# A change to a kernel

A Trainium2 kernel in raw Bass. Each change is traced through the code before it is run; then its result is given, and at the end why.

## The inputs

From the reference program:

~~~python
D_MODEL = 1024
BATCH = 1
SEQ = 256
DEPTH = 2
DEC_BATCH = 8
DEC_SEQ = 8
PAST_LEN = 1024
PAGE_SIZE = 128
D_MIX = D_MODEL
D_A = D_MIX // 2
H_A = 4
DV_A = D_A // H_A
DQK_A = DV_A // 2
D_B = D_MIX - D_A
H_B = 4
DK_B = D_B // H_B
DV_B = D_B // H_B
CONV_W = 4
CHUNK = 64
Q_BLOCK = 128
D_FF = 2816
N_EXPERTS = 8
TOP_K = 2
D_FF_E = 2816
ALPHA = (2 * DEPTH) ** 0.25
BETA_INIT = (8 * DEPTH) ** -0.25
LN_EPS = 1e-5
N_DENSE = (DEPTH + 1) // 2
N_MOE = DEPTH // 2
A_Q = 2 * H_A * DQK_A
A_K = 2 * H_A * DQK_A
A_V = H_A * DV_A
B_QKV = 3 * D_B
B_BETA = H_B
B_DECAY = H_B
B_GATE = D_B
D_IN = A_Q + A_K + A_V + B_QKV + B_BETA + B_DECAY + B_GATE
SPLIT_IDX = (A_Q, A_Q + A_K, A_Q + A_K + A_V, A_Q + A_K + A_V + B_QKV,
             A_Q + A_K + A_V + B_QKV + B_BETA, A_Q + A_K + A_V + B_QKV + B_BETA + B_DECAY)
kernel_name = 'hymba_diffattn_gdn_deepnorm_adaln_step'
~~~

The reference program's inputs, by name, type and shape:

~~~text
x_prompt: float32 [1, 256, 1024]
x_sample: float32 [8, 8, 1024]
cache_k: float32 [2, 80, 128, 4, 128]
cache_v: float32 [2, 80, 128, 4, 128]
state_conv: float32 [2, 8, 3, 1536]
state_delta: float32 [2, 8, 4, 128, 128]
page_table: int32 [8, 8]
c_prompt: float32 [1, 1024]
c_sample: float32 [8, 1024]
w_in: float32 [2, 1024, 3592]
w_out: float32 [2, 1024, 1024]
lam_params: float32 [2, 4, 64]
subln_a: float32 [2, 128]
conv_w: float32 [2, 4, 1536]
a_log: float32 [2, 4]
dt_bias: float32 [2, 4]
norm_b: float32 [2, 128]
ada_w: float32 [2, 1024, 6144]
ada_b: float32 [2, 6144]
ln1_g: float32 [2, 1024]
ln1_b: float32 [2, 1024]
ln2_g: float32 [2, 1024]
ln2_b: float32 [2, 1024]
dense_w_up: float32 [1, 1024, 5632]
dense_w_down: float32 [1, 2816, 1024]
moe_router: float32 [1, 1024, 8]
moe_router_b: float32 [1, 8]
moe_w_up: float32 [1, 8, 1024, 5632]
moe_w_down: float32 [1, 8, 2816, 1024]
~~~

## The kernel

This version passes the check below. Parts that the changes do not touch are left out, as marked.

~~~python
from contextlib import ExitStack
import math
import numpy as np
import concourse.bass as bass
from concourse import mybir
ALU = mybir.AluOpType
ACT = mybir.ActivationFunctionType
AX = mybir.AxisListType
F32 = mybir.dt.float32
I32 = mybir.dt.int32
P = 128
D = 1024
KT = D // P
# ... lines 14 to 16 left out
NS = NSEQ * DSEQ
NTOK = SEQ + NS
DEPTH = 2
# ... lines 20 to 27 left out
NE = 8
# ... lines 29 to 31 left out
ALPHA = (2 * DEPTH) ** 0.25
LN_EPS = 1e-5
NEG = -1e30
LAM_INIT = [0.8 - 0.6 * math.exp(-0.3 * l) for l in range(DEPTH)]
SLOPE = [2.0 ** (-8.0 * (h + 1) / H) for h in range(H)]
LEVELS = [1, 2, 4, 8, 16, 32, 64]
TILES = [(0, 128), (128, 128), (256, 64)]
RING = 6
CH = 256
ADA_W = 2 * D
ADA_LATE = 2 * KT
WIN_COLS = [0, 256, 512, 768] + [1536 + 256 * j for j in range(6)] + [3080, 3336]
N_WIN = len(WIN_COLS)
N_VO = [6 + ADA_LATE + KT, 6 + ADA_LATE]
UP = FF // CH
DN_ROWS = [(0, 8), (8, 8), (16, 6)]
MLP_CH = 2 * UP + 4 * len(DN_ROWS)
MLP_POS = 36
POS_WIN = [KT, KT + N_WIN + N_VO[0] + MLP_POS]
POS_VO = [p + N_WIN for p in POS_WIN]
POS_MLP = [p + n for p, n in zip(POS_VO, N_VO)]
POS_ADA = [p + 2 for p in POS_VO]
POS_NEXT = POS_ADA[0] + ADA_LATE
POS_WO = [p - 4 for p in POS_MLP]
C_ID, C_TRI, C_TRIS, C_SAME, C_LEV = 0, 128, 256, 320, 384
C_SEQM = C_LEV + 7 * 128
C_LOW = C_SEQM + 8
C_ROW = C_LOW + 64
C_IOTA = C_ROW + 3
C_GRP = C_IOTA + NTOK
# ... lines 62 to 68 stand in the diff
BGROUPS = [(512 * c, 512) for c in range(5)] + [(2560, 256)]
STAGES = [(0, 5, 6), (1, 4, 7), (2, 3)]
N_ST = len(STAGES)
ST_POS = [0, 108, 216]
XN = 512
BLOCKS = XN // P
LAYOUTS = [[((0, 224), (224, 32), (256, 32)), ((0, 320), (320, 32), (352, 32)),
            ((0, 224), (320, 128), (224, 96)), ((0, 320), (320, 96), (416, 96))],
           [((0, 224), (256, 64), (224, 32)), ((0, 320), (320, 64), (384, 32)), ((0, 224), (320, 128), (224, 96))],
           [((0, 96), (96, 96)), ((0, 128), (128, 128)), ((0, 224), (224, 160))]]
PARTS = [[(64, 2, 0, 0), (32, 4, 64, 64)], [(64, 2, 128, 0), (32, 4, 96, 64)]]
TALL = [[(0, 128, 0), (128, 96, 2)], [(0, 32, 0), (32, 128, 2)]]
SIDE = 36
def up_turn(x, j):
    return 6 * (j // 2) + j % 2 if x == 0 else 6 * (j // 4) + 2 + j % 4
def down_turn(x, d):
    return 72 + up_turn(x, d)
def columns(segments):
    return max(c0 + n for c0, n in segments)
def blocks_of(segments):
    n = columns(segments)
    return [min(P, n - b) for b in range(0, n, P)]
def groups_of(n):
    return P // n if n in (32, 64) else 1
def row_pieces(c0, n):
    reach = {0: 128, 32: 32, 64: 64, 96: 32}
    out, at = [], 0
    while at < n:
        d = (c0 + at) % P
        m = min(reach[d], reach[at % P], n - at)
        out.append(((c0 + at) // P, d, at, m))
        at += m
    return out
def constant_tables():
    c = np.zeros((P, NC), np.float32)
    j, i = np.arange(P)[:, None], np.arange(P)[None, :]
    c[:, C_ID:C_ID + P] = j == i
    c[:, C_TRI:C_TRI + P] = j <= i
    js, is_ = j[:NS], i[:, :NS]
    c[:NS, C_TRIS:C_TRIS + NS] = (js <= is_) & (js // DSEQ == is_ // DSEQ)
    c[:NS, C_SAME:C_SAME + NS] = js // DSEQ == is_ // DSEQ
    for n, s in enumerate(LEVELS):
        c[:, C_LEV + n * P:C_LEV + (n + 1) * P] = (i // (2 * s) == j // (2 * s)) & (i % (2 * s) >= s) & (j % (2 * s) < s)
    c[:NS, C_SEQM:C_SEQM + 8] = np.arange(NS)[:, None] // DSEQ == np.arange(8)[None, :]
    e, f = np.arange(8)[:, None], np.arange(8)[None, :]
    c[:, C_LOW:C_LOW + 64] = (f < e).astype(np.float32).reshape(1, 64)
    row = np.arange(P)
    rh, ra, rm, rt = row // 32, (row // 16) % 2, (row // 8) % 2, row % 8
    c[:, C_ROW] = [SLOPE[h] for h in rh]
    c[:, C_ROW + 1] = rm == 0
    c[:, C_ROW + 2] = rm == 1
    c[:, C_GRP:C_GRP + 9] = (row % 32)[:, None] == np.arange(9)[None, :]
    for a in range(2):
# ... lines 122 to 128 stand in the diff
        dp[:, qt] = np.where(q >= k, k - q, NEG)
    ds = (np.arange(PAST)[None, :] - (PAST + rt[:, None])).astype(np.float32)
    dn = np.full((P, NPAIR, NS), NEG, np.float32)
    for i in range(NPAIR):
        for u in range(NS):
            seen = (2 * i + ra == u // DSEQ) & (u % DSEQ <= rt)
            dn[:, i, u] = np.where(seen, u % DSEQ - rt, NEG)
    return c, dp.reshape(P, 2 * SEQ), ds, dn.reshape(P, NPAIR * NS)
REGION = 12544
ARENA = 3 * 512 + 4 * P + 2 * SEQ + PAST + NPAIR * NS + DEPTH * 256 + 12 * 27 + 3 * 512
class Chain:
    def __init__(self, eng, sem):
        self.eng, self.sem, self.n, self.extra, self.start = eng, sem, 0, 0, 0
    def __call__(self, ins):
        self.n += 1
        ins.then_inc(self.sem, 1)
        self.eng.wait_ge(self.sem, self.extra + self.n)
    def loop(self, reg, per):
        self.extra, self.start = reg * per, self.n
    def done(self, per, times):
        assert self.n - self.start == per, (self.n - self.start, per)
        self.extra, self.n = 0, self.start + per * times
def trunk_kernel(nc, x_p, x_s, cache_k, cache_v, st_conv, st_delta, ptab, c_p, c_s, w_in, w_out, lam_p,
                 subln, conv_w, a_log, dt_bias, norm_b, ada_w, ada_b, ln1_g, ln1_b, ln2_g, ln2_b,
                 dw_up, dw_dn, m_r, m_rb, mw_up, mw_dn, t_c, t_dp, t_ds, t_dn,
                 y_p, y_s, k_p, v_p, cv_p, dl_p, k_s, v_s, cv_s, dl_s):
    with ExitStack() as ctx:
# ... lines 156 to 159 left out
        ps = ctx.enter_context(nc.psum_tensor("ps", [P, 8, 512], F32))
# ... lines 161 to 173 left out
        mod = sb("mod", [P, DEPTH, 48, 9])
# ... lines 175 to 185 left out
        lamb = piece(DEPTH * 256).rearrange("p (l n) -> p l n", l=DEPTH)
# ... lines 187 to 190 left out
        C = sb("C", [P, NC])
# ... lines 192 to 196 left out
        wba = sb("wba", [P, DEPTH * KT + 3, 8])
        wr = sb("wr", [P, KT + 3, NE])
        small = sb("small", [P, 128])
        route = sb("route", [P, 3, 3, NE + 1])
        cls = sb("cls", [P, NE], I32)
        order = sb("order", [P, NE], I32)
        lamw = sb("lamw", [P, 8])
        lamc = sb("lamc", [P, DEPTH, 2])
        adt = sb("adt", [P, 2, DEPTH, H])
        brb = sb("brb", [P, NE])
        pt_sb = sb("pt_sb", [1, NSEQ * NPG], I32)
        rowb = mixT[:, :, :].rearrange("p k t -> p (k t)")[0:27, 0:3 * 512]
        ctmp = sb("ctmp", [P, 2, NTOK])
# ... lines 210 to 231 left out
        Gb1, bbs1, DT, LT, QK1, X1, PP1, XT1, qd1, rT, rr, vn, kd1, s2, oG, sG = [g4() for _ in range(16)]
# ... lines 233 to 239 left out
        Gb0, bbs0, QK0, XT0, kd0, LM0, X0, PP0 = [g4() for _ in range(8)]
# ... lines 241 to 248 left out
        hrow = cut(3 * D).rearrange("p (a n) -> p a n", a=3)
# ... lines 250 to 252 left out
        Sel, SelG = [cut(3 * XN).rearrange("p (a t) -> p a t", a=3) for _ in range(2)]
# ... lines 254 to 258 left out
        silS, ffr = [piece(512) for _ in range(2)]
# ... lines 260 to 265 left out
        ident = C[:, C_ID:C_ID + P]
        tri = C[:, C_TRI:C_TRI + P]
# ... lines 268 to 293 left out
        s_narc = sem("narrow_products")
# ... lines 295 to 333 left out
        s_sO = sem("s_out")
# ... lines 335 to 374 left out
        s_hr = sem("h_rows")
        s_sel = sem("experts_chosen")
        s_pos = sem("slots_counted")
        s_route = sem("routing_ready")
# ... lines 379 to 395 left out
        s_fa = sem("expert_summed")
# ... lines 397 to 400 left out
        s_out = sem("outputs_stored")
# ... lines 402 to 422 left out
        def by_code(eng, i, code):
            c = eng.value_load(cls[0:1, i:i + 1], min_val=0, max_val=8)
# ... lines 425 to 437 left out
        def tables(sp):
# ... lines 439 to 441 left out
            ld(C[:], t_c)
            ld(xrow[:, 0:2, :], x_p[0].rearrange("(a p) n -> p a n", p=P))
            ld(xrow[0:NS, 2, :], x_s.rearrange("s t n -> (s t) n"))
            for l in range(DEPTH):
                ld(lamb[:, l, :], lam_p[l:l + 1].rearrange("o a b -> o (a b)").to_broadcast([P, 256]))
# ... lines 447 to 454 left out
        def late_tables(sp):
# ... lines 456 to 461 left out
            for l in range(DEPTH):
                ld_late(wba[:, l * KT:(l + 1) * KT, :], w_in[l][:, 3072:3080].rearrange("(k p) n -> p k n", p=P))
                ld_late(adt[:, 0, l, :], a_log[l:l + 1, :].to_broadcast([P, H]))
                ld_late(adt[:, 1, l, :], dt_bias[l:l + 1, :].to_broadcast([P, H]))
            ld_late(wr[:, 0:KT, :], m_r[0].rearrange("(k p) n -> p k n", p=P))
            ld_late(brb[:], m_rb[0:1, :].to_broadcast([P, NE]))
        N_TABLES, N_LATE = 16 * 15, 16 * 11
        @block.sync
        def _(sp):
# ... lines 471 to 497 left out
            for l in range(DEPTH):
# ... lines 499 to 516 left out
                else:
                    sp.wait_ge(s_mB, 3 * l)
                    sp.wait_ge(s_out, 16 * 8 * l)
# ... lines 520 to 535 left out
                else:
                    sp.wait_ge(s_route, 1)
                    for i, ranks in enumerate(STAGES):
                        ids = [sp.value_load(order[0:1, r:r + 1], min_val=0, max_val=NE - 1) for r in ranks]
# ... lines 540 to 573 left out
        def _(pool):
# ... lines 575 to 582 left out
            nc.gpsimd.memset(wba[:, DEPTH * KT:, :], 0.0).then_inc(s_ones, 1)
            nc.gpsimd.memset(wr[:, KT:, :], 0.0).then_inc(s_ones, 1)
            pool.wait_ge(s_pt, 16)
            def store(dst, src):
                pool.dma_start(dst, src).then_inc(s_out, 16)
            for l in range(DEPTH):
                if l > 0:
                    pool.wait_ge(s_mB, 3 * l)
                    pool.wait_ge(s_out, 16 * 8 * l)
# ... lines 592 to 595 left out
                        if not isinstance(s, int) or s > 0 or l > 0:
                            pool.wait_ge(s_kt, 64 * l + s * NPG + p - 7)
                        if isinstance(s, int) and s == 0 and p == 4:
                            pool.wait_ge(s_va, 2 * (l + 1))
                        pool.dma_start(key_slot(p), cache_k[l, bass.ds(pg, 1)].rearrange("o k h d -> (o k) (h d)")
                                       ).then_inc(s_kf[p], 16)
                pages(0)
                with pool.Fori(1, NSEQ) as s:
                    pages(s)
                numbers = [pool.value_load(pt_sb[0:1, bass.ds((NSEQ - 1) * NPG + p, 1)], min_val=0, max_val=NPOOL - 1) for p in range(NPG)]
                for p, pg in enumerate(numbers):
                    pool.wait_ge(s_kt, 64 * l + 57 + p)
                    pool.dma_start(key_slot(p), cache_v[l, bass.ds(pg, 1)].rearrange("o k h d -> (o k) (h d)")).then_inc(s_kf[p], 16)
                pool.wait_ge(s_va, 2 * (l + 1))
                store(v_p[l, 0].rearrange("(a p) h d -> p a (h d)", p=P), va[:, 0:2, :])
                store(v_s[l].rearrange("s t h d -> (s t) (h d)"), va[0:NS, 2, :])
                pool.wait_ge(s_kst, l + 1)
                store(k_p[l, 0].rearrange("(a p) h d -> p a (h d)", p=P), kst[:, 0:2, :])
                store(k_s[l].rearrange("s t h d -> (s t) (h d)"), kst[0:NS, 2, :])
                pool.wait_ge(s_tailc, l + 1)
                store(cv_p[l, 0], rowb[0:3, :])
                store(cv_s[l].rearrange("s r n -> (s r) n"), rowb[3:27, :])
                pool.wait_ge(s_gSc, 34 * l + 1)
                pool.dma_start(Ss, st_delta[l].rearrange("s h k v -> k s h v")).then_inc(s_S0, 16)
                pool.wait_ge(s_gSc, 34 * l + 2)
                store(dl_p[l, 0].rearrange("h k v -> k h v"), Sp[:])
                pool.wait_ge(s_gSc, 34 * l + 34)
# ... lines 623 to 628 stand in the diff
            pool.wait_ge(s_out, 16 * 18)
        @block.tensor
        def _(pe):
            mm, tr = nc.tensor.matmul, nc.tensor.transpose
            def ln_mean(n, ks):
                for k in ks:
                    pe.wait_ge(s_lnin, KT * n + k + 1)
                    m = mm(ps[:, 0, 0:NTOK], mean1[:], xT[:, k, :], start=(k == 0), stop=(k == KT - 1))
                    if k == KT - 1:
                        m.then_inc(s_mean, 1)
            def ln(n, k0=0):
                ln_mean(n, range(k0, KT))
                for k in range(KT):
                    if k % 2 == 0:
                        pe.wait_ge(s_sq, 4 * n + k // 2 + 1)
                    m = mm(ps[:, 1, 0:NTOK], mean1[:], sq[:, k, :], start=(k == 0), stop=(k == KT - 1))
                m.then_inc(s_mean, 1)
            def take(pos, e=0):
                pe.wait_ge(*full(pos, e))
                return chunk(pos)
            def fill(n, b):
                for _ in range(n):
                    mm(ps[:, b, 0:P], onesm[:], mean1[:], start=True, stop=True)
            def two_tiles(w, b, rhs, n=NTOK, nk=KT, first=True, last=True):
                for o in range(2):
                    for k in range(nk):
                        m = mm(ps[:, b + o, 0:n], w[:, k, o * P:(o + 1) * P], rhs[:, k, 0:n],
# ... lines 656 to 663 left out
            def narrow_rows(n, b):
                pe.wait_ge(s_narc, n + 1)
                for t, (c0, nt) in enumerate(TILES):
                    m = mm(ps[0:nt, b, 8 * t:8 * t + 8], lnv[:, c0:c0 + nt], C[:, C_GRP:C_GRP + 8], start=True, stop=True)
                return m
            def h_ready(m):
                fill(14, 3)
# ... lines 671 to 697 left out
            def pack(segs, i):
                N = columns(segs)
                pe.wait_ge(s_prep, i + 1)
                for k in range(KT):
                    pe.wait_ge(s_fa, KT * i + k + 1)
                    for t in range(3):
                        m = mm(ps[:, k, 0:N], hrow[:, t, k * P:(k + 1) * P], Sel[:, t, 0:N], start=(t == 0), stop=(t == 2))
# ... lines 705 to 734 left out
            def small_up(segs, j, i):
                g, j = j // 8, j % 24
                c0, M = segs[1 + g // 3]
                G = groups_of(M)
# ... lines 739 to 774 left out
            def turn_small(segs, g, i):
                G = groups_of(segs[1 + g // 3][1])
# ... lines 777 to 804 left out
            def down_small(segs, d, i):
                e, d = d // 12, d % 12
                M = segs[1 + e][1]
                G = groups_of(M)
# ... lines 809 to 880 left out
            def two_experts(segs, i):
                n_act, n_dve = 2 * i, 3 * i
                pack(segs, i)
                for x in range(2):
                    c0, n = segs[x]
                    for j in range(24):
# ... lines 887 to 900 left out
                        for kk in range(2):
# ... lines 902 to 904 left out
                            if n == 96:
                                for M, G, t0, _ in PARTS[x]:
# ... lines 907 to 918 left out
                    for d in range(12):
# ... lines 920 to 929 left out
                        for ff_ in range(nf):
                            f = f0 + ff_
                            if n == 96:
                                for M, G, _, o in PARTS[x]:
# ... lines 934 to 952 left out
            fill(24, 7)
# ... lines 954 to 984 left out
            for l in range(DEPTH):
# ... lines 986 to 1025 left out
                for b in range(4):
# ... lines 1027 to 1031 left out
                    if b == 3:
                        fill(2, 3)
                    for o in range(2):
                        m = mm(ps[:, 6 - 2 * (b % 2) + o, 0:NTOK], onesm[:], ctmp[:, o, :], start=True, stop=True)
                    m.then_inc(s_l2s, 1)
                units = [(h, qt) for h in range(H) for qt in range(2)]
                def scores(u):
                    h, qt = units[u]
                    nk = P * (qt + 1)
                    if u == 0:
                        fill(8, 3)
# ... lines 1043 to 1134 left out
                def turn_out(i):
                    g = NPAIR * l + i
                    for a in range(2):
                        pe.wait_ge(s_ob, 2 * g + a + 1)
                        m = mm(ps[:, 6, 32 * a:32 * (a + 1)], ob[:, a, :], C[:, C_PAIR + 32 * a:C_PAIR + 32 * (a + 1)],
# ... lines 1140 to 1168 left out
                fill(12, 7)
                pe.wait_ge(s_bt, l + 1)
                pe.wait_ge(s_l2d, 4 * (l + 1))
                def prepare(T):
# ... lines 1173 to 1178 left out
                    for h in range(H):
                        mm(ps[:, 1, h * P:h * P + nt], gcol[:, h:h + 1].to_broadcast([nt, P]), triT, start=True, stop=True)
                    for h in range(H):
                        m = mm(ps[:, 2, h * P:h * P + nt], bcol[:, h:h + 1].to_broadcast([nt, P]), ident[0:nt, 0:nt],
# ... lines 1183 to 1193 left out
                def levels(tiles):
                    nt, w = P, len(tiles)
                    for v in range(7):
                        for x, T in enumerate(tiles):
                            i0 = 17 * l + w * v + x
                            LM_, X_ = c3(PREP[T][8], nt), c3(PREP[T][9], nt)
                            if v == 0:
                                X_ = ident.rearrange("p (o t) -> p o t", o=1).to_broadcast([P, H, P])
                                if x == 1:
                                    fill(16, 7)
# ... lines 1204 to 1211 left out
                        if 1 <= v <= H:
# ... lines 1213 to 1216 left out
                            mm(ps[:, 4 + g % 2, 0:NTOK], onesm[:], ctmp[:, g % 2, :], start=True, stop=True).then_inc(s_os, 1)
# ... lines 1218 to 1231 left out
                def sample_gates():
                    triT, same = C[0:NS, C_TRIS:C_TRIS + NS], C[0:NS, C_SAME:C_SAME + NS]
                    mm(ps[0:NS, 5, 0:4], triT, small[0:NS, 32:36], start=True, stop=True)
                    mm(ps[0:NS, 5, 4:8], same, small[0:NS, 32:36], start=True, stop=True)
                    for h in range(H):
                        mm(half(0, h, P), small[0:NS, 32 + h:33 + h].to_broadcast([NS, P]), triT, start=True, stop=True)
                    for h in range(H):
                        m = mm(half(0, H + h, P), small[0:NS, 44 + h:45 + h].to_broadcast([NS, P]), ident[0:NS, 0:NS], start=True, stop=True)
# ... lines 1240 to 1250 left out
                def sample_level(v, which):
                    i0, i1 = 17 * l + 14 + v, 14 * l + 12 + v - 1
                    LM_, X_, XT_, PP_ = [c3(PREP[2][i], NS)[0:NS] for i in (8, 9, 3, 10)]
                    if which == 1:
                        if v == 0:
                            X_ = ident.rearrange("p (o t) -> p o t", o=1).to_broadcast([P, H, P])[0:NS, :, 0:NS]
# ... lines 1257 to 1307 left out
                def meanwhile(ks, n):
# ... lines 1309 to 1311 left out
                    if l or not ks:
                        fill(n, 6)
                def all_outputs():
# ... lines 1315 to 1348 left out
                    for h in range(H):
                        for b in range(2):
                            m = mm(ps[:, 3, h * P + 64 * b:h * P + 64 * b + 64], Rsb[:, 512 * b + h * P:512 * b + (h + 1) * P],
                                   C[:, C_KQ:C_KQ + 64], start=True, stop=True)
# ... lines 1353 to 1359 left out
                    fill(2, 1)
# ... lines 1361 to 1379 left out
                fill(20, 7)
# ... lines 1381 to 1386 left out
                fill(10, 0)
                pe.wait_ge(s_mB, 3 * (l + 1))
                pe.wait_ge(s_mA, H * (l + 1))
                for c in range(4):
                    if c == 1:
                        pe.wait_ge(s_gSc, 34 * l + 34)
                    w = take(POS_WO[l] + c)
                    two_tiles(w, 2 * c, mixT).then_inc(s_chunk, 1)
                    if c:
                        ln_mean(4 * l + 1, (2 * c - 2, 2 * c - 1))
                ln(4 * l + 1, 6)
                ln(4 * l + 2)
                h_ready(2 * l + 1)
                if l == 0:
                    dense()
                else:
                    narrow(wr, 7)
                    narrow_rows(DEPTH, 6).then_inc(s_rt, 1)
                    for t, (c0, nt) in enumerate(TILES):
                        for k in range(KT):
                            m = tr(ps[0:nt, 2 * t + k // 4, (k % 4) * P:(k % 4 + 1) * P], hT[:, k, c0:c0 + nt], ident)
                    m.then_inc(s_hrT, 1)
                    pe.wait_ge(s_sel, 1)
                    for t, (c0, nt) in enumerate(TILES):
                        for u in range(t + 1):
                            nu = TILES[u][1]
                            mm(ps[0:nt, 7, 8 * t:8 * t + 8], onesm[0:nu, 0:nt] if u < t else tri[0:nt, 0:nt], route[0:nu, 0, u, 0:NE],
                               start=(u == 0), stop=(u == t))
# ... lines 1415 to 1420 stand in the diff
                        by_code(pe, i, lambda segs: (three_experts if i < 2 else two_experts)(segs, i))
                ln(4 * l + 3, 6 if l == 0 else 0)
            pe.wait_ge(s_lnin, KT * 8 + KT)
            for t, (c0, nt) in enumerate(TILES):
                for k in range(KT):
                    m = tr(ps[0:nt, 2 * t + k // 4, (k % 4) * P:(k % 4 + 1) * P], xT[:, k, c0:c0 + nt], ident)
                m.then_inc(s_yT, 1)
        @block.scalar
        def _(act):
            A = nc.scalar.activation
            link = Chain(act, s_ca)
            def ln_exp_table():
                nc.scalar.preload_act_table_set("natural_log_exp_and_others")
            def ln_stats(n):
                for p in range(4):
                    act.wait_ge(s_xc, 4 * n + p + 1)
                    A(sq[:, 2 * p:2 * p + 2, :], xc[:, 2 * p:2 * p + 2, :], ACT.Square).then_inc(s_sq, 1)
                act.wait_ge(s_mean, 2 * n + 2)
                link(A(lnv[:], ps[:, 1, 0:NTOK], ACT.Ln, bias=cols[:, 0:1]))
                A(rstd[:, 0, :], lnv[:], ACT.Exp, scale=-0.5).then_inc(s_rstd, 1)
            def ln_mod(n, l, half):
                if n > 0:
                    ln_stats(n)
                act.wait_ge(*mods(l, half))
                for k in range(KT):
                    act.wait_ge(s_xn, 4 * n + k // 2 + 1)
                    A(hT[:, k, 0:SEQ], xc[:, k, 0:SEQ], ACT.Identity, scale=mod[:, l, 24 * half + 8 + k, 0:1],
# ... lines 1448 to 1474 left out
            for l in range(DEPTH):
# ... lines 1476 to 1484 left out
                def conv_silu(f):
                    act.wait_ge(s_conv, 12 * l + f + 1)
                    A(pB[:, f, 0:NTOK], ctmp[:, f % 2, :], ACT.Silu).then_inc(s_csil, 1)
# ... lines 1488 to 1508 left out
                for b in range(5):
                    if b < 4:
                        if b >= 1:
                            act.wait_ge(s_l2s, 4 * l + b)
                        A(ctmp[:], pB[:, 2 * b:2 * b + 2, 0:NTOK], ACT.Square).then_inc(s_l2q, 1)
# ... lines 1514 to 1602 left out
                def square_out(h):
                    if h >= 2:
                        act.wait_ge(s_os, H * l + h - 1)
                    A(ctmp[:, h % 2, :], oA[:, h, :], ACT.Square).then_inc(s_oq, 1)
# ... lines 1607 to 1611 left out
                def decays(T):
# ... lines 1613 to 1615 left out
                    G = c3(ps[:, 1, :], nt) if T < 2 else ps[:, 0, 0:256].rearrange("p (h t) -> p h t", h=H)
# ... lines 1617 to 1738 left out
                def silu_small(segs, g, i):
                    M = segs[1 + g // 3][1]
# ... lines 1741 to 1750 left out
                def turn_small(segs, g, i):
                    M = segs[1 + g // 3][1]
# ... lines 1753 to 1783 left out
                def two_experts(segs, i):
                    pack(segs, i)
                    for x in range(2):
# ... lines 1787 to 1807 left out
                        if n == 96:
                            M, G, t0, _ = PARTS[x][0]
# ... lines 1810 to 1825 left out
                act.wait_ge(s_out, 16 * (8 * l + 6))
                if l == 0:
                    silu(POS_MLP[0], 0, 0, NTOK, True)
                else:
                    act.wait_ge(s_out, 16 * 8 * DEPTH)
                    act.wait_ge(s_hrT, 1)
                    for t, (c0, nt) in enumerate(TILES):
                        A(hrow[0:nt, t, :].rearrange("p (a n) -> p a n", a=2), ps[0:nt, 2 * t:2 * t + 2, :], ACT.Copy).then_inc(s_hr, 1)
                    act.wait_ge(s_rtm, 1)
                    A(small[:, 72:96], small[:, 72:96], ACT.Exp).then_inc(s_rte, 1)
                    act.wait_ge(s_route, 2)
                    for i in range(N_ST):
# ... lines 1838 to 1844 left out
        def _(dve):
            V = nc.vector
            link = Chain(dve, s_cd)
            def ln(n):
                dve.wait_ge(s_mean, 2 * n + 1)
                for p in range(4):
                    V.tensor_tensor(xc[:, 2 * p:2 * p + 2, :], xT[:, 2 * p:2 * p + 2, :],
                                    ps[:, 0:1, 0:NTOK].to_broadcast([P, 2, NTOK]), ALU.subtract).then_inc(s_xc, 1)
                dve.wait_ge(s_rstd, n + 1)
                for p in range(4):
                    V.tensor_tensor(xc[:, 2 * p:2 * p + 2, :], xc[:, 2 * p:2 * p + 2, :],
                                    rstd[:, 0:1, :].to_broadcast([P, 2, NTOK]), ALU.mult).then_inc(s_xn, 1)
            def seqs(t):
                return t.rearrange("p k (s r) -> p k s r", r=DSEQ)
            def per_seq(l, f0, nf):
                m = mod[:, l, f0:f0 + nf, 1:9].rearrange("p k (s o) -> p k s o", o=1)
                return m.to_broadcast([P, nf, NSEQ, DSEQ])
            def ln_mod(n, l, half):
# ... lines 1863 to 1867 left out
                V.tensor_tensor(seqs(hT[:, :, SEQ:]), seqs(hT[:, :, SEQ:]), per_seq(l, 24 * half, 8), ALU.add).then_inc(s_hs, 1)
                V.tensor_scalar(xT[:], xT[:], ALPHA, None, ALU.mult).then_inc(s_xa, 1)
            def residual(src, k0, l, half):
# ... lines 1871 to 1873 left out
                for o in range(2):
                    V.scalar_tensor_tensor(out=xT[:, k0 + o, 0:SEQ], in0=src[:, o, 0:SEQ], scalar=mod[:, l, g0 + o, 0:1],
                                           in1=xT[:, k0 + o, 0:SEQ], op0=ALU.mult, op1=ALU.add)
                t = seqs(ctmp[:, :, 0:NS])
                dve.wait_ge(s_lnin, KT * (4 * l + 2 * half + 1) + k0)
                link(V.tensor_tensor(t, seqs(src[:, :, SEQ:NTOK]), per_seq(l, g0, 2), ALU.mult))
                V.tensor_tensor(xT[:, k0:k0 + 2, SEQ:], xT[:, k0:k0 + 2, SEQ:], ctmp[:, :, 0:NS], ALU.add).then_inc(s_lnin, 2)
# ... lines 1881 to 1884 left out
            def mod_add(l, q, bank):
                dve.wait_ge(s_adT, 3 * l + q + 1)
                for h in range(2):
                    f = 16 * q + 8 * h
                    V.scalar_tensor_tensor(out=mod[:, l, f:f + 8, :], in0=ps[:, bank, 72 * h:72 * h + 72].rearrange("p (f j) -> p f j", j=9),
                                           scalar=1.0 if (q, h) in ((0, 1), (2, 0)) else 0.0,
                                           in1=vecT[:, 0, 48 * l + f:48 * l + f + 8].rearrange("p (f o) -> p f o", o=1).to_broadcast([P, 8, 9]),
                                           op0=ALU.add, op1=ALU.add).then_inc(s_modev, 1)
            ln(0)
            for l in range(DEPTH):
                for a in range(2):
                    link(V.tensor_tensor(ctmp[:, 0, 0:64], lamb[:, l, 128 * a:128 * a + 64], lamb[:, l, 128 * a + 64:128 * a + 128], ALU.mult))
                    m = V.tensor_reduce(lamw[:, a:a + 1], ctmp[:, 0, 0:64], AX.X, ALU.add)
# ... lines 1898 to 1902 left out
                link(V.tensor_scalar(lamc[:, l, 0:1], lamw[:, 4:5], -LAM_INIT[l], None, ALU.add))
                link(V.scalar_tensor_tensor(out=lamc[:, l, 1:2], in0=C[:, C_ROW + 2:C_ROW + 3], scalar=lamc[:, l, 0:1],
                                            in1=C[:, C_ROW + 1:C_ROW + 2], op0=ALU.mult, op1=ALU.add))
# ... lines 1906 to 1913 left out
                for f in range(12):
# ... lines 1915 to 1918 left out
                    out_s = ctmp[:, f % 2, SEQ:].rearrange("p (s r) -> p s r", r=DSEQ)
                    out_p = ctmp[:, f % 2, 0:SEQ]
# ... lines 1921 to 1923 left out
                    for i in range(1, CW):
                        m = V.scalar_tensor_tensor(out=out_p, in0=pB[:, f, i:i + SEQ], scalar=wc(i), in1=out_p, op0=ALU.mult, op1=ALU.add)
                        m = V.scalar_tensor_tensor(out=out_s, in0=smp[:, :, i:i + DSEQ], scalar=wc(i), in1=out_s, op0=ALU.mult, op1=ALU.add)
# ... lines 1927 to 1930 left out
                V.tensor_copy(lnv[:], ps[:, 6, 0:NTOK]).then_inc(s_narc, 1)
# ... lines 1932 to 1938 left out
                bc3 = lambda t: t.rearrange("p (o e) -> p o e", o=1).to_broadcast([P, 3, H])
                link(V.tensor_tensor(u, ba[:, :, 4:8], bc3(adt[:, 1, l, :]), ALU.add))
# ... lines 1941 to 1961 left out
                link(V.tensor_scalar(small[:, 36:48], small[:, 36:48], 1.0, None, ALU.add))
                link(V.reciprocal(small[:, 36:48], small[:, 36:48]))
                link(V.scalar_tensor_tensor(out=small[:, 24:36], in0=small[:, 24:36], scalar=0.0, in1=small[:, 48:60],
                                            op0=ALU.max, op1=ALU.add))
                link(V.tensor_tensor(u, u, bc3(small[:, 60:64]), ALU.mult))
                V.tensor_scalar(small[:, 24:36], small[:, 24:36], -1.0, None, ALU.mult).then_inc(s_bt, 1)
                def p_max(uu):
# ... lines 1969 to 1973 left out
                    for m_ in range(2):
                        m = V.scalar_tensor_tensor(out=scb[:, uu % 2, 512 * m_:512 * m_ + nk], in0=dP[:, qt, 0:nk], scalar=SLOPE[h],
                                                   in1=ps[:, 2 * (uu % 2) + m_, 0:nk], op0=ALU.mult, op1=ALU.add)
                    link(m)
                    V.tensor_reduce(small[:, 100 + 4 * (uu % 2):102 + 4 * (uu % 2)],
                                    scb[:, uu % 2, 0:1024].rearrange("p (a n) -> p a n", a=2)[:, :, 0:nk],
                                    AX.X, ALU.max, negate=True).then_inc(s_pM, 1)
                def p_probs(uu):
# ... lines 1982 to 1988 left out
                    V.scalar_tensor_tensor(out=p1, in0=p2, scalar=small[:, b + 1:b + 2], in1=p1, op0=ALU.mult, op1=ALU.add).then_inc(s_pA, 1)
# ... lines 1990 to 1997 left out
                def pair(i):
# ... lines 1999 to 2002 left out
                    link(V.scalar_tensor_tensor(out=scb[:, 0, 0:512], in0=dS[:, 0:512], scalar=C[:, C_ROW:C_ROW + 1],
                                                in1=ps[:, 2, :], op0=ALU.mult, op1=ALU.add))
                    V.tensor_reduce(small[:, 109:110], scb[:, 0, 0:512], AX.X, ALU.max, negate=True)
                    dve.wait_ge(s_sS, g + 1)
                    V.scalar_tensor_tensor(out=scb[:, 0, 512:PAST], in0=dS[:, 512:PAST], scalar=C[:, C_ROW:C_ROW + 1],
                                           in1=ps[:, 3, :], op0=ALU.mult, op1=ALU.add)
                    link(V.scalar_tensor_tensor(out=scb[:, 0, PAST:PAST + NS], in0=dN[:, bass.ds(i, 1), :].rearrange("p o n -> p (o n)"),
                                                scalar=C[:, C_ROW:C_ROW + 1], in1=ps[:, 4, 0:NS], op0=ALU.mult, op1=ALU.add))
                    link(V.tensor_reduce(small[:, 108:109], scb[:, 0, 512:], AX.X, ALU.max, negate=True))
# ... lines 2012 to 2032 left out
                if l > 0:
                    dve.wait_ge(s_out, 16 * 8 * l)
                V.memset(Sp[:], 0.0)
                def level_mask(T, v):
                    nt = TILES[T][1]
                    lm = C[0:nt, C_LEV + v * P:C_LEV + v * P + nt].rearrange("p (o t) -> p o t", o=1).to_broadcast([nt, H, nt])
# ... lines 2039 to 2059 left out
                def first_masks(T):
# ... lines 2061 to 2063 left out
                    mask = (C[0:nt, C_TRIS:C_TRIS + nt] if T == 2 else tri).rearrange("p (o t) -> p o t", o=1).to_broadcast([nt, H, nt])
# ... lines 2065 to 2073 left out
                    idb = ident[0:nt, 0:nt].rearrange("p (o t) -> p o t", o=1).to_broadcast([nt, H, nt])
# ... lines 2075 to 2078 left out
                def level_update(T, v, lev, i0, i1):
                    nt = TILES[T][1]
                    X_, XT_ = c3(PREP[T][9], nt)[0:nt], c3(PREP[T][3], nt)[0:nt]
                    if v == 0:
                        idb = ident[0:nt, 0:nt].rearrange("p (o t) -> p o t", o=1).to_broadcast([nt, H, nt])
# ... lines 2084 to 2115 left out
                def prompt_state(T):
# ... lines 2117 to 2119 left out
                    for h in range(H):
                        m = V.scalar_tensor_tensor(out=Sp[:, h, :], in0=Sp[:, h, :], scalar=c3(PREP[T][0], nt)[:, h, nt - 1:nt],
                                                   in1=ps[:, 3, h * P:(h + 1) * P], op0=ALU.mult, op1=ALU.add)
# ... lines 2123 to 2130 left out
                def sample_states():
                    nt = NS
                    def masked_keys(h):
                        for half in range(2):
                            m = V.tensor_tensor(kdm[h % 2][half].rearrange("p (s k) -> p s k", s=4),
                                                c3(kd2, P)[:, h:h + 1, :].to_broadcast([P, 4, P]),
                                                C[:, C_SEQM + 4 * half:C_SEQM + 4 * half + 4].rearrange("p (s o) -> p s o", o=1).to_broadcast([P, 4, P]),
# ... lines 2138 to 2144 left out
                    V.tensor_tensor(c3(oG, nt), c3(ps[:, 4, :], nt), c3(qd2, nt), ALU.add).then_inc(s_goa, 1)
                    if l == 0:
                        mod_add(1, 0, 7)
                    for h in range(H):
                        dve.wait_ge(s_gS, 6 * l + 3 + h)
                        for s in range(NSEQ):
                            V.scalar_tensor_tensor(out=Ss[:, s, h, :], in0=Ss[:, s, h, :], scalar=c3(Gb2, nt)[:, h, 8 * s + 7:8 * s + 8],
                                                   in1=ps[:, (5, 2)[h % 2] + s // 4, (s % 4) * P:(s % 4 + 1) * P], op0=ALU.mult, op1=ALU.add
# ... lines 2153 to 2159 left out
                dve.wait_ge(s_out, 16 * (8 * l + 6))
# ... lines 2161 to 2195 left out
                def select(segs, ids, table, what):
                    for t in range(3):
                        for (c0, n), e in zip(segs, ids):
                            col = lambda w: route[:, w, t, bass.ds(e, 1)]
                            m = V.tensor_scalar(table[:, t, c0:c0 + n], C[:, C_IOTA:C_IOTA + n], col(2), col(what), ALU.is_equal, ALU.mult)
                    return m
                def ranked(i):
                    return [dve.value_load(order[0:1, r:r + 1], min_val=0, max_val=NE - 1) for r in STAGES[i]]
                def prepare_stage(i):
                    ids = ranked(i)
                    by_code(dve, i, lambda segs: select(segs, ids, Sel, 0).then_inc(s_prep, 1))
# ... lines 2207 to 2226 left out
                def ff_small(segs, g, i):
                    M = segs[1 + g // 3][1]
# ... lines 2229 to 2238 left out
                def small_rows(segs, e, i):
                    c0, M = segs[1 + e]
                    G = groups_of(M)
# ... lines 2242 to 2267 left out
                def two_experts(segs, i, ids):
                    select(segs, ids, SelG, 1).then_inc(s_prepg, 1)
                    for x in range(2):
# ... lines 2271 to 2284 left out
                                                    ps[:, 4:4 + nt // 2, :].rearrange("p b (u n) -> p (b u) n", u=2)[:, :, 0:n], ALU.mult)
                            m.then_inc(s_sf, 1)
                        dve.wait_ge(*moe_done(i, SIDE * x + 35))
                        if n == 96:
                            M, G, t0, _ = PARTS[x][1]
                            for g in range(G):
                                m = V.tensor_copy(frow[t0 % P:t0 % P + M, t0 // P, 256 * g:256 * (g + 1)], ps[M * g:M * (g + 1), 5, 0:256])
                        elif n == P:
                            m = V.tensor_copy(frow[:, x, 512:1024], ps[:, 5, :])
                        else:
                            r0, nr, b = TALL[x][1]
                            t0 = segs[x][0] + r0
                            m = V.tensor_copy(frow[t0 % P:t0 % P + nr, t0 // P, :].rearrange("p (b n) -> p b n", b=2), ps[0:nr, b:b + 2, :])
                        m.then_inc(s_fb, 1)
                def stage(i):
                    if i + 1 < N_ST:
                        dve.wait_ge(s_xeT, KT * (i + 1))
                        prepare_stage(i + 1)
                    ids = ranked(i)
                    by_code(dve, i, lambda segs: (three_experts if i < 2 else two_experts)(segs, i, ids))
                    for k in range(KT):
                        dve.wait_ge(s_cb, KT * i + k + 1)
                        dve.wait_ge(s_fa, KT * (i + 1))
                        V.tensor_tensor(mixT[:, k, :], mixT[:, k, :], ps[:, k, 0:NTOK], ALU.add).then_inc(s_fa, 1)
                if l == 0:
                    swiglu(POS_MLP[0], 0, 0, NTOK, range(UP))
                    for d in range(4):
# ... lines 2312 to 2385 stand in the diff
                    for d in range(4):
                        residual(mixT[:, 2 * d:2 * d + 2, :], 2 * d, l, 1)
                ln(4 * l + 3)
_INS = ['x_prompt', 'x_sample', 'cache_k', 'cache_v', 'state_conv', 'state_delta', 'page_table', 'c_prompt', 'c_sample',
        'w_in', 'w_out', 'lam_params', 'subln_a', 'conv_w', 'a_log', 'dt_bias', 'norm_b', 'ada_w', 'ada_b',
        'ln1_g', 'ln1_b', 'ln2_g', 'ln2_b', 'dense_w_up', 'dense_w_down', 'moe_router', 'moe_router_b', 'moe_w_up', 'moe_w_down']
_OUTS = [(1, SEQ, D), (NSEQ, DSEQ, D), (DEPTH, 1, SEQ, H, P), (DEPTH, 1, SEQ, H, P), (DEPTH, 1, 3, 1536), (DEPTH, 1, H, P, P),
         (DEPTH, NSEQ, DSEQ, H, P), (DEPTH, NSEQ, DSEQ, H, P), (DEPTH, NSEQ, 3, 1536), (DEPTH, NSEQ, H, P, P)]
def kernel(**inputs):
    import concourse.bacc as _bacc
    from concourse.bass_utils import run_bass_kernel_spmd as _run
    nc = _bacc.Bacc("TRN2", target_bir_lowering=False, num_devices=1)
    arrays, args = {}, []
    host = [(n, np.ascontiguousarray(inputs[n])) for n in _INS]
    host += list(zip(("table_c", "table_dp", "table_ds", "table_dn"), constant_tables()))
    for name, a in host:
        arrays[f"in_{name}_dram"] = a
        args.append(nc.dram_tensor(f"in_{name}_dram", a.shape, mybir.dt.from_np(a.dtype), kind="ExternalInput").ap())
    for i, shape in enumerate(_OUTS):
        args.append(nc.dram_tensor(f"out_{i}_dram", shape, F32, kind="ExternalOutput").ap())
    trunk_kernel(nc, *args)
    r = _run(nc, [arrays], core_ids=[0])
    return tuple(r.results[0][f"out_{i}_dram"] for i in range(len(_OUTS)))
~~~

## The check

Each version is built for the chip and then run in the instruction-level simulator with its race detector on. The run must end, and the outputs must be finite and agree with the reference within bounds. A version can fail by a data race, a semaphore race, a deadlock, NaN or inf, wrong values, a read of memory that it has not written, or a refusal by the build. The simulator fills memory that was never written with NaN and refuses most reads of bytes that still belong to an earlier tile.

## Change 1, to the kernel above

~~~diff
--- before.py
+++ after.py
@@ -62,7 +62,9 @@
 C_PAIR = C_GRP + 9
 C_KQ = C_PAIR + 64
 C_QV = C_KQ + 64
-NC = C_QV + 8
+C_LIM = C_QV + 17
+C_ADD = C_LIM + 9
+NC = C_ADD + 9
 NPAIR = NSEQ // 2
 LEAD = 4
 GROUPS = [(0, 1024), (1024, 1024), (2048, 768)]
@@ -122,7 +124,10 @@
         c[:, C_PAIR + 32 * a:C_PAIR + 32 * (a + 1)] = (ra == a)[:, None] & ((8 * rh + rt)[:, None] == np.arange(32)[None, :])
     c[:, C_KQ:C_KQ + 64] = (row % 32 < 16)[:, None] & ((32 * ((row // 8) % 2) + 8 * rh + rt)[:, None] == np.arange(64)[None, :])
     c[:, C_IOTA:C_IOTA + NTOK] = np.arange(1, NTOK + 1)[None, :]
-    c[:, C_QV:C_QV + 8] = np.arange(8)
+    limits = [(0, 224, 1), (5, 32, 2), (5, 32, 0), (1, 224, 1), (4, 64, 2), (7, 32, 2), (2, 96, 1), (2, 128, 1), (2, 128, 0)]
+    c[:, C_QV:C_QV + 17] = list(range(8)) + [r for r, _, _ in limits]
+    c[:, C_LIM:C_LIM + 9] = [n for _, n, _ in limits]
+    c[:, C_ADD:C_ADD + 9] = [w for _, _, w in limits]
     dp = np.full((P, 2, SEQ), NEG, np.float32)
     for qt in range(2):
         q, k = qt * P + np.arange(P)[:, None], np.arange(SEQ)[None, :]
@@ -623,6 +628,9 @@
                 store(dl_s[l].rearrange("s h k v -> k s h v"), Ss)
             pool.wait_ge(s_chunk, POS_WO[1] + 4)
             nc.gpsimd.memset(mixT[:], 0.0).then_inc(s_fa, KT)
+            pool.wait_ge(s_fa, KT)
+            pool.wait_ge(s_out, 16 * 8 * DEPTH)
+            nc.gpsimd.memset(hrow[64:P, 2, :], 0.0).then_inc(s_hr, 1)
             pool.wait_ge(s_y, 3)
             store(y_p[0].rearrange("(a p) n -> p a n", p=P), yrow[:, 0:2, :])
             store(y_s.rearrange("s t n -> (s t) n"), yrow[0:NS, 2, :])
@@ -1415,6 +1423,7 @@
                     for u, (c0, nu) in enumerate(TILES):
                         m = mm(ps[:, 7, 24:32], onesm[0:nu, :], route[0:nu, 0, u, 0:NE], start=(u == 0), stop=(u == 2))
                     m.then_inc(s_pos, 1)
+                    fill(24, 6)
                     pe.wait_ge(s_hr, 4)
                     pe.wait_ge(s_route, 2)
                     for i in range(N_ST):
@@ -2312,74 +2321,69 @@
                         dve.wait_ge(s_chunk, POS_MLP[0] + 2 * UP + 3 * d + 3)
                         residual(ps[:, 2 * d:2 * d + 2, :], 2 * d, l, 1)
                 else:
+                    V.memset(route[:], 0.0)
+                    V.memset(small[:, 64:96], 0.0)
                     dve.wait_ge(s_nar, DEPTH + 1)
                     V.tensor_copy(lnv[:], ps[:, 7, 0:NTOK]).then_inc(s_narc, 1)
+                    dve.wait_ge(s_narc, DEPTH + 1)
                     dve.wait_ge(s_rt, 1)
                     lg = small[:, 72:96].rearrange("p (t e) -> p t e", e=8)
-                    V.memset(route[:], 0.0)
-                    link(V.memset(small[:, 64:96], 0.0))
                     V.tensor_tensor(lg[:, 0:2, :], ps[:, 6, 0:16].rearrange("p (t e) -> p t e", e=8),
                                     brb[:].rearrange("p (o e) -> p o e", o=1).to_broadcast([P, 2, 8]), ALU.add)
                     link(V.tensor_tensor(small[0:NS, 88:96], ps[0:NS, 6, 16:24], brb[0:NS, :], ALU.add))
                     sel = route[:, 0, :, 0:NE]
-                    pw = ctmp[:, 0, 0:64].rearrange("p (i j) -> p i j", i=8)
-                    pw2 = ctmp[:, 1, 0:64].rearrange("p (i j) -> p i j", i=8)
-                    low = C[:, C_LOW:C_LOW + 64].rearrange("p (i j) -> p i j", i=8)
-                    for t in range(3):
-                        lj = lg[:, t:t + 1, :].to_broadcast([P, 8, 8])
-                        li = small[:, 72 + 8 * t:80 + 8 * t].rearrange("p (i o) -> p i o", o=1).to_broadcast([P, 8, 8])
-                        V.tensor_tensor(pw, lj, li, ALU.is_equal)
-                        link(V.tensor_tensor(pw2, lj, li, ALU.is_gt))
-                        link(V.tensor_tensor(pw, pw, low, ALU.mult))
-                        link(V.tensor_tensor(pw, pw, pw2, ALU.add))
-                        link(V.tensor_reduce(sel[:, t, :], pw, AX.X, ALU.add))
+                    pw3 = ctmp[:, 0, 0:192].rearrange("p (t i j) -> p t i j", t=3, i=8)
+                    pw4 = ctmp[:, 1, 0:192].rearrange("p (t i j) -> p t i j", t=3, i=8)
+                    low = C[:, C_LOW:C_LOW + 64]
+                    lj = small[:, 72:96].rearrange("p (t o e) -> p t o e", t=3, o=1).to_broadcast([P, 3, 8, 8])
+                    li = small[:, 72:96].rearrange("p (t e o) -> p t e o", t=3, o=1).to_broadcast([P, 3, 8, 8])
+                    V.tensor_tensor(pw3, lj, li, ALU.is_equal)
+                    link(V.tensor_tensor(pw4, lj, li, ALU.is_gt))
+                    link(V.tensor_tensor(pw3, pw3, low.rearrange("p (o i j) -> p o i j", o=1, i=8).to_broadcast([P, 3, 8, 8]), ALU.mult))
+                    link(V.tensor_tensor(pw3, pw3, pw4, ALU.add))
+                    link(V.tensor_reduce(sel, pw3, AX.X, ALU.add))
                     V.tensor_scalar(sel, sel, 2.0, None, ALU.is_lt).then_inc(s_sel, 1)
                     dve.wait_ge(s_sel, 1)
                     link(V.tensor_reduce(small[:, 64:67], lg, AX.X, ALU.max))
                     mx = small[:, 64:67].rearrange("p (t o) -> p t o", o=1).to_broadcast([P, 3, 8])
                     V.tensor_tensor(lg, lg, mx, ALU.subtract).then_inc(s_rtm, 1)
+                    dve.wait_ge(s_pos, 1)
+                    link(V.tensor_copy(small[:, 0:8], ps[:, 7, 24:32]))
+                    pw = ctmp[:, 0, 0:64].rearrange("p (i j) -> p i j", i=8)
+                    pw2 = ctmp[:, 1, 0:64].rearrange("p (i j) -> p i j", i=8)
+                    pick = ctmp[:, 1, 64:64 + 17 * 8].rearrange("p (i j) -> p i j", j=8)
+                    worth = ctmp[:, 0, 64:64 + 17 * 8].rearrange("p (i j) -> p i j", j=8)
+                    cnt = small[:, 0:8].rearrange("p (o e) -> p o e", o=1).to_broadcast([P, 8, 8])
+                    cnt9 = small[:, 0:8].rearrange("p (o e) -> p o e", o=1).to_broadcast([P, 9, 8])
+                    own = small[:, 0:8].rearrange("p (e o) -> p e o", o=1).to_broadcast([P, 8, 8])
+                    V.tensor_tensor(pw, cnt, own, ALU.is_equal)
+                    link(V.tensor_tensor(pw2, cnt, own, ALU.is_gt))
+                    link(V.tensor_tensor(pw, pw, low.rearrange("p (i j) -> p i j", i=8), ALU.mult))
+                    link(V.tensor_tensor(pw, pw, pw2, ALU.add))
+                    link(V.tensor_reduce(small[:, 8:16], pw, AX.X, ALU.add))
+                    V.tensor_copy(route[:, 2, 0:2, 0:NE], ps[:, 7, 0:16].rearrange("p (t e) -> p t e", e=8))
+                    V.tensor_copy(route[0:NS, 2, 2, 0:NE], ps[0:NS, 7, 16:24])
+                    rank = small[:, 8:16].rearrange("p (o e) -> p o e", o=1).to_broadcast([P, 17, 8])
+                    place = C[:, C_QV:C_QV + 17].rearrange("p (q o) -> p q o", o=1).to_broadcast([P, 17, 8])
+                    number = C[:, C_IOTA:C_IOTA + 8].rearrange("p (o e) -> p o e", o=1).to_broadcast([P, 8, 8])
+                    link(V.tensor_tensor(pick, rank, place, ALU.is_equal))
+                    V.tensor_tensor(worth[:, 0:8, :], pick[:, 0:8, :], number, ALU.mult)
+                    link(V.tensor_tensor(worth[:, 8:17, :], pick[:, 8:17, :], cnt9, ALU.mult))
+                    link(V.tensor_reduce(small[:, 16:33], worth, AX.X, ALU.add))
+                    V.tensor_scalar(order[:], small[:, 16:24], -1.0, None, ALU.add).then_inc(s_route, 1)
+                    link(V.tensor_tensor(small[:, 33:42], small[:, 24:33], C[:, C_LIM:C_LIM + 9], ALU.is_gt))
+                    link(V.tensor_tensor(small[:, 33:42], small[:, 33:42], C[:, C_ADD:C_ADD + 9], ALU.mult))
+                    link(V.tensor_reduce(small[:, 48:51], small[:, 33:42].rearrange("p (i j) -> p i j", i=N_ST), AX.X, ALU.add))
+                    V.tensor_copy(cls[:, 0:N_ST], small[:, 48:51]).then_inc(s_route, 1)
+                    dve.wait_ge(s_out, 16 * 8 * DEPTH)
+                    dve.wait_ge(s_fa, KT)
+                    dve.wait_ge(s_route, 2)
+                    prepare_stage(0)
                     dve.wait_ge(s_rte, 1)
                     link(V.tensor_tensor(lg, lg, sel, ALU.mult))
                     link(V.tensor_reduce(small[:, 64:67], lg, AX.X, ALU.add))
                     link(V.reciprocal(small[:, 64:67], small[:, 64:67]))
                     link(V.tensor_tensor(route[:, 1, :, 0:NE], lg, mx, ALU.mult))
-                    dve.wait_ge(s_pos, 1)
-                    V.tensor_copy(route[:, 2, 0:2, 0:NE], ps[:, 7, 0:16].rearrange("p (t e) -> p t e", e=8))
-                    V.tensor_copy(route[0:NS, 2, 2, 0:NE], ps[0:NS, 7, 16:24])
-                    link(V.tensor_copy(small[:, 0:8], ps[:, 7, 24:32]))
-                    cnt = small[:, 0:8].rearrange("p (o e) -> p o e", o=1).to_broadcast([P, 8, 8])
-                    own = small[:, 0:8].rearrange("p (e o) -> p e o", o=1).to_broadcast([P, 8, 8])
-                    V.tensor_tensor(pw, cnt, own, ALU.is_equal)
-                    link(V.tensor_tensor(pw2, cnt, own, ALU.is_gt))
-                    link(V.tensor_tensor(pw, pw, low, ALU.mult))
-                    link(V.tensor_tensor(pw, pw, pw2, ALU.add))
-                    link(V.tensor_reduce(small[:, 8:16], pw, AX.X, ALU.add))
-                    rank = small[:, 8:16].rearrange("p (o e) -> p o e", o=1).to_broadcast([P, 8, 8])
-                    place = C[:, C_QV:C_QV + 8].rearrange("p (q o) -> p q o", o=1).to_broadcast([P, 8, 8])
-                    number = C[:, C_IOTA:C_IOTA + 8].rearrange("p (o e) -> p o e", o=1).to_broadcast([P, 8, 8])
-                    link(V.tensor_tensor(pw, rank, place, ALU.is_equal))
-                    link(V.tensor_tensor(pw2, pw, number, ALU.mult))
-                    link(V.tensor_reduce(small[:, 16:24], pw2, AX.X, ALU.add))
-                    V.tensor_scalar(order[:], small[:, 16:24], -1.0, None, ALU.add).then_inc(s_route, 1)
-                    link(V.tensor_tensor(pw2, pw, cnt, ALU.mult))
-                    link(V.tensor_reduce(small[:, 24:32], pw2, AX.X, ALU.add))
-                    over = lambda o, r, lim, w: V.tensor_scalar(small[:, 32 + o:33 + o], small[:, 24 + r:25 + r], float(lim), float(w), ALU.is_gt, ALU.mult)
-                    over(0, 0, 224, 1)
-                    over(1, 5, 32, 2)
-                    over(2, 5, 32, 0)
-                    over(3, 1, 224, 1)
-                    over(4, 4, 64, 2)
-                    over(5, 7, 32, 2)
-                    over(6, 2, 96, 1)
-                    over(7, 2, 128, 1)
-                    link(over(8, 2, 128, 0))
-                    link(V.tensor_reduce(small[:, 48:51], small[:, 32:41].rearrange("p (i j) -> p i j", i=N_ST), AX.X, ALU.add))
-                    V.tensor_copy(cls[:, 0:N_ST], small[:, 48:51]).then_inc(s_route, 1)
-                    dve.wait_ge(s_out, 16 * 8 * DEPTH)
-                    V.memset(hrow[64:P, 2, :], 0.0).then_inc(s_hr, 1)
-                    dve.wait_ge(s_fa, KT)
-                    dve.wait_ge(s_route, 2)
-                    prepare_stage(0)
                     for i in range(N_ST):
                         stage(i)
                     dve.wait_ge(s_fa, KT * (N_ST + 1))
~~~

### Trace

1. Hunks in order.
   - Constants: `C_QV` widens from 8 to 17 columns, then `C_LIM` (9) and `C_ADD` (9); `NC` grows by 27.
   - Table: one `limits` list fills the three fields.
   - Pool: after the `mixT` memset, waits on `s_fa` and `s_out`, then a memset of `hrow[64:P, 2, :]` that increments `s_hr`.
   - PE: `fill(24, 6)` after the `s_pos` increment, bank 6.
   - DVE: memsets of `route` and `small[:, 64:96]` move ahead of the `s_nar` wait; `s_narc` is awaited; top-2 ranking is batched over three tiles; ordering and class work moves ahead of the `s_rte` wait; nine compares become vector operations; `prepare_stage(0)` precedes the gate weights; the hrow memset leaves DVE.

2. Constant layout. The list has 8 + 9 = 17 values for `C_QV:C_QV + 17`; `C_LIM` starts at +17, `C_ADD` 9 later, `NC` 9 after that. The numpy table and `C` both use `NC`, and `ld(C[:], t_c)` remains one DMA, so `N_TABLES` is unaffected. Growth is 27 × 4 = 108 bytes per partition. The full SBUF total cannot be formed, because many allocations are left out.

3. Early memsets. Does another engine still use `small[:, 64:96]`? DVE reaches this point after layer 1's `ln(4l+2)` work, which depends on ACT statistics and PE means issued after the attention and out-projection work. The printed PE reads of `small` (32:36, 44:48) lie elsewhere and earlier. The formerly linked memset now has no link. The next instruction, the `lnv` copy, increments `s_narc`, and `dve.wait_ge(s_narc, DEPTH + 1)` follows. Two layer copies give 2, this one gives 3 = DEPTH + 1. The Trainium skill's PSUM page calls the VectorE queue strict FIFO, so the completed copy stands behind both memsets before `lg` is written.

4. Does that wait deadlock? The copy needs `s_nar` 3, from PE's `narrow(wr, 7)`. PE then waits `s_narc` 3 in `narrow_rows(DEPTH, 6)` and raises `s_rt`. DVE waits `s_rt` only after its copy. There is no cycle.

5. Batched ranking. `pw3` is [P,3,8,8] in `ctmp[:, 0, 0:192]`, `pw4` the same in row 1; NTOK is 320, so both fit. `lj` gives l[t,j] with strides 8,0,1; `li` gives l[t,i] with strides 8,1,0; `low` is repeated over t. For t=0, 1 and 2 this equals the removed loop body. Are three free dimensions legal for a two-input operation? The unchanged `per_seq` addition already issues [P,8,8,8] with a zero stride inside, on the same instruction kind. The reduce gives [P,3,8] into `route[:, 0, :, 0:NE]`. Every dependent pair has a link between; `is_equal` is covered by the link on `is_gt` behind it.

6. Unused rows of tile 2. `small[NS:, 88:96]` stays zero, so `sel` there marks experts 0 and 1, as before. Counts read `route[0:nu]` only. `route[64:, 2, 2, :]` stays zero from the memset, while iota starts at 1, so `Sel` is zero on those rows.

7. PE fill. Can it collide with the DVE read of logits in bank 6? Those reads are the two `lg` additions, the second linked, and both precede `s_sel`. PE passes `pe.wait_ge(s_sel, 1)` before the counting matmuls and the fill. ACT may still read banks 0 to 5 for `hrow`, and DVE may read bank 7; bank 6 is distinct from all of them. Nothing reads the fill, and `pack` later opens with `start=(t == 0)`. `onesm` and `mean1` are used by earlier fills.

8. Order and class values. `small[:, 0:8]` holds the counts, linked. `pw` and `pw2` sit in columns 0:64; `worth` and `pick` occupy 64:200 of rows 0 and 1, with no overlap. Row q of `pick` marks the expert whose rank is `place[q]`. Rows 0:8 multiply by the expert number 1..8; rows 8:17 multiply by `cnt9`. The reduction writes 17 columns, 16:33: numbers in 16:24, counts in 24:33. `order` subtracts 1 as before.

9. Thresholds. Columns 33:42 are count > limit, then multiplied by weight, each linked. Stage 0: (rank 0, 224, 1), (5, 32, 2), (5, 32, 0). Stage 1: (1, 224, 1), (4, 64, 2), (7, 32, 2). Stage 2: (2, 96, 1), (2, 128, 1), (2, 128, 0). They match the removed `over` calls in stage, rank, limit and weight. The reduce over i=3 gives 48:51, copied to `cls`; `s_route` reaches 2.

10. Overlap with ACT's Exp. After `s_rtm`, ACT rewrites `small[:, 72:96]`. DVE meanwhile touches columns 0:42 and 48:51, `ctmp`, `route`, `order` and `cls`. The regions are disjoint, and `dve.wait_ge(s_rte, 1)` still precedes `lg * sel` and the overwrite of 64:67.

11. `prepare_stage(0)` before the gates. `select(..., Sel, 0)` reads `route` planes 2 and 0. Plane 0 is complete at `s_sel`; the plane 2 copies precede several links and `dve.wait_ge(s_route, 2)`. Plane 1 serves `SelG`, selected inside `stage`, after the linked plane 1 multiply. Could `Sel` now land on bytes ACT still uses, since `s_rte` no longer precedes it? ACT's remaining work is the hrow copies, into a separate `cut`, and the Exp; earlier ACT work feeds `hT`, whose PE transposes precede `s_pos`. The `s_out` and `s_fa` waits stay before the write.

12. `s_hr` count. ACT gives one per tile, 3; Pool gives 1; PE waits 4, so all are needed. ACT writes rows 0:64 of plane 2, Pool rows 64:128: disjoint. Pool's `s_fa` wait is met by its own +8; DVE adds to `s_fa` only after its own KT wait, so no other increment can stand in. Pool's `s_out` 256 counts 16 stores already issued by Pool, so it ends.

13. Pool memset against older users of the region. The waits and links that stood before it on DVE no longer shield it. Pool first waits `s_chunk` at `POS_WO[1] + 4`, the end of the four output-projection chunks. Those waited `s_mB`, `s_mA` and `s_gSc` 34l + 34, so attention and state work is complete; the stores are covered by `s_out`. Whether `xc` or `sq`, still live during the following layer norms, share these bytes stands in left-out lines; nothing printed shows such overlap. Pool's later `s_y` wait has no new dependent.

14. Weighing. No printed line yields a race, cycle, wrong index or illegal operand. The riskiest new access is Pool's early write to `hrow[64:P, 2, :]`, closed for older users by `pool.wait_ge(s_chunk, POS_WO[1] + 4)` and the `s_out` wait; the residual doubt is hidden aliasing, which would be a data race. The forecast is that the version passes.

Verdict before the run: it passes the check (chance of passing: 84 in 100).

### Result

The version passed the check. It also gave the right result on a Trainium2 chip.

## Why change 1 passed

A near version failed with a data race:

~~~text
RaceCondition: Single-core race (core 0)
READ(route) without proper synchronization with prior op WRITE(route) which is DVE instruction #949, but this READ is only synchronized with DVE instructions through #948.
Prior Instruction I-26914 : DVE TensorCopy out=[dt.float32@route_set+72:[[81, 64], [1, 8]]] in=[dt.float32@ps_set+3600:[[4096, 64], [1, 8]]] 
[cut]
~~~

From that version to this one:

~~~diff
--- before.py
+++ after.py
@@ -2363,4 +2363,5 @@
                     link(V.tensor_reduce(small[:, 8:16], pw, AX.X, ALU.add))
                     V.tensor_copy(route[:, 2, 0:2, 0:NE], ps[:, 7, 0:16].rearrange("p (t e) -> p t e", e=8))
+                    V.tensor_copy(route[0:NS, 2, 2, 0:NE], ps[0:NS, 7, 16:24])
                     rank = small[:, 8:16].rearrange("p (o e) -> p o e", o=1).to_broadcast([P, 17, 8])
                     place = C[:, C_QV:C_QV + 17].rearrange("p (q o) -> p q o", o=1).to_broadcast([P, 17, 8])
@@ -2375,5 +2376,4 @@
                     link(V.tensor_reduce(small[:, 48:51], small[:, 33:42].rearrange("p (i j) -> p i j", i=N_ST), AX.X, ALU.add))
                     V.tensor_copy(cls[:, 0:N_ST], small[:, 48:51]).then_inc(s_route, 1)
-                    V.tensor_copy(route[0:NS, 2, 2, 0:NE], ps[0:NS, 7, 16:24])
                     dve.wait_ge(s_out, 16 * 8 * DEPTH)
                     dve.wait_ge(s_fa, KT)
~~~

The easiest place to break is the slot-number table in `route` plane 2, because `prepare_stage(0)` was moved ahead of the gate work and reads it through `col(2)` in `select`. DVE must be ordered, by a wait on a semaphore or an explicit drain, after every write to that plane. Here `V.tensor_copy(route[0:NS, 2, 2, 0:NE], ps[0:NS, 7, 16:24])` has no increment of its own, but it stands before `link(V.tensor_tensor(pick, rank, place, ALU.is_equal))`, later links and the `cls` copy, on which `dve.wait_ge(s_route, 2)` waits.

The near version put the copy after the `cls` copy. The message fits exactly: output offset 72 is (2·3+2)·9, PSUM offset 3600 is 7·512+16, and the pattern covers 64 partitions by 8. The write is #949 and the read is ordered only through #948, likely the `cls` copy. The message does not print the reader, which is likely the tile-2 `select`.

The deciding rule is that program order on DVE does not order a read after a write, and a wait or an explicit drain must cover the writer; the message shows that order missing for this pair. The Trainium skill's VectorE page agrees that the DRAIN after every DVE op does not make such a read safe. It also says that one intervening DVE operation removed the stale read, and six `select` instructions for tiles 0 and 1 would intervene, so harm on the chip is unclear; the near version there is not run.

The trace in hindsight. The forecast was right. Step 11 decided it: "The plane 2 copies precede several links and `dve.wait_ge(s_route, 2)`" holds here; in the near version the tile-2 copy still preceded that wait, but no link or increment came after it. The recounts hold: 17 picked rows, `pick` and `worth` in 64:200, `s_narc` at 3, `s_hr` at 3 + 1 = 4, and 8 stores per layer giving 256 on `s_out`. Step 3 drew completion order from the FIFO statement, and its account of older readers of `small` used only printed ones. Step 13 left hidden aliasing of `hrow` open, and steps 2 and 11 also leaned on allocations not printed. The passed check settles for the checker that space suffices (the build) and that no such overlap races in this run (the simulator). The separate chip run gave the right result.

To carry over. When a table's reader is moved earlier on the Vector engine, check that each unsignalled write to the table, partial last tile included, is covered by a wait, for example one on the increment of a later compute instruction of the writing engine, or by an explicit drain.
